# A change to a kernel

A Trainium2 kernel in Tile for eight cores. Each change is traced through the code before it is run; then its result is given, and at the end why.

## The inputs

From the reference program:

~~~python
D_MODEL = 2048
BATCH = 1
SEQ = 512
DEPTH = 1
GRID_W = 64
R_HEADS = 16
R_HEAD_DIM = 64
R_WIDTH = R_HEADS * R_HEAD_DIM
DECAY_LORA = 64
ICLR_LORA = 64
A_Q_HEADS = 16
A_KV_HEADS = 4
A_HEAD_DIM = 64
A_GROUP = A_Q_HEADS // A_KV_HEADS
A_WIDTH = A_Q_HEADS * A_HEAD_DIM
A_KV_WIDTH = A_KV_HEADS * A_HEAD_DIM
AXIS_DIM = A_HEAD_DIM // 2
Q_BLOCK = 128
ROPE_THETA = 10000.0
N_BRANCHES = 2
NORM_EPS = 1e-6
GN_EPS = 64e-5
SHIFT_SIZES = (R_WIDTH, R_WIDTH, R_WIDTH, 2 * DECAY_LORA, 2 * ICLR_LORA)
SHIFT_WIDTH = 3 * R_WIDTH + 2 * DECAY_LORA + 2 * ICLR_LORA
REST_SIZES = (R_WIDTH, A_WIDTH, A_KV_WIDTH, A_KV_WIDTH, A_WIDTH, N_BRANCHES * D_MODEL)
D_IN = SHIFT_WIDTH + 2 * R_WIDTH // 2 * 1 + 2 * A_WIDTH + 2 * A_KV_WIDTH + N_BRANCHES * D_MODEL - R_WIDTH + R_WIDTH // 1 * 0
kernel_name = "hybrid_rwkv7_axial_gqa_gated_block"
_first_inputs = setup_float32
_narrow_inputs = setup_float32
~~~

The reference program's inputs, by name, type and shape, before any split over the cores:

~~~text
x: bfloat16 [1, 512, 2048]
norm_g: bfloat16 [1, 2048]
w_in: bfloat16 [1, 2048, 11008]
shift_mu: bfloat16 [1, 2, 3328]
w0: bfloat16 [1, 2, 1024]
w_up: bfloat16 [1, 2, 64, 1024]
a0: bfloat16 [1, 2, 1024]
a_up: bfloat16 [1, 2, 64, 1024]
k_k: bfloat16 [1, 1024]
k_a: bfloat16 [1, 1024]
r_k: bfloat16 [1, 1024]
gn_w: bfloat16 [1, 1024]
gn_b: bfloat16 [1, 1024]
q_norm_g: bfloat16 [1, 64]
k_norm_g: bfloat16 [1, 64]
w_branch_rwkv: bfloat16 [1, 1024, 2048]
w_branch_attn: bfloat16 [1, 1024, 2048]
w_out: bfloat16 [1, 2048, 2048]
final_norm_g: bfloat16 [2048]
~~~

## The kernel

This version passes the check below. Parts that the changes do not touch are left out, as marked.

~~~python
# ... lines 1 to 8 stand in the diff
ALU = mybir.AluOpType
AX = mybir.AxisListType
ALL = ("core_a", "core_b", "hbm")
GROUPS = [list(range(8))]
T, D, KT = 512, 2048, 16
NC4 = 12
KDEC = float(np.exp(-0.5))
# ... lines 16 to 31 left out
def _constants():
    p = np.arange(128)
    ident = np.eye(128)
    blockones = (p[:, None] // 64 == p[None, :] // 64).astype(np.float64)
    center = ident - blockones / 64.0
    perm = np.zeros((128, 128))
# ... lines 38 to 41 left out
    dup = low * (p[:, None] == p[None, :] % 64)
    dperm = np.concatenate([perm[:, 0:64], perm[:, 0:64]], axis=1) * low
    ones64 = low * np.ones((128, 128))
    q = p % 64
    f = np.arange(64)
    masks = []
    for d in range(2):
        before = (q[:, None] < f[None, :]) if d == 0 else (q[:, None] > f[None, :])
        upto = before | (q[:, None] == f[None, :])
        after = (q[:, None] > f[None, :]) if d == 0 else (q[:, None] < f[None, :])
        masks += [-1.0 * before, 1.0 * upto, -1.0 * after]
    eye = (q[:, None] == f[None, :]).astype(np.float64)
    cb = np.concatenate([ident, blockones, center, perm, dup, dperm, ones64] + masks + [eye], axis=1)
# ... lines 55 to 58 left out
    cs = np.concatenate([np.cos(ang)[:, pair].T, np.sin(ang)[:, pair].T], axis=1)
    return cb.astype(ml_dtypes.bfloat16), cs.astype(np.float32)
def kernel(tc, ins, outs):
    nc = tc.nc
    V, A, G, PE, SP = nc.vector, nc.scalar, nc.gpsimd, nc.tensor, nc.sync
    x, w_in, out = ins["x"], ins["w_in"], outs[0]
    pid = nc.partition_id()
# ... lines 66 to 100 stand in the diff
            G.dma_start(out=prow[14 + i:15 + i, :], in_=ins[nm][0:1, :])
# ... lines 102 to 107 stand in the diff
            o = 0
            for col, c in parts:
                eng.dma_start(out=t[:, :, o:o + c],
                              in_=w_in[0, :, bass.ds(col, c)].rearrange("(k p) c -> p k c", p=128))
                o += c
            return t
        def load2(name, rows, nk=KT):
            ts = []
            for i in range(nk // 8):
                t = S([128, 8, 256], f"{name}{i}", tag="c4", bufs=NC4)
# ... lines 118 to 130 stand in the diff
        cs = S([128, 2 * T], "cs", F32, tag="PTc", bufs=1)
        SP.dma_start(out=cs[:], in_=cs_d[:, :])
        cosT, sinT = cs[:, 0:T], cs[:, T:2 * T]
        epsx = S([128, 1], "epsx", F32)
        V.memset(epsx[:], 1e-6)
        epsgn = S([128, 1], "epsgn", F32)
        V.memset(epsgn[:], 64e-5)
        ln220 = S([128, 1], "ln220", F32)
# ... lines 139 to 155 stand in the diff
        V.tensor_scalar(half[:, 4:5], pc(15), 0.5, None, ALU.mult)
        V.tensor_scalar(half[:, 5:6], pc(15), -0.5, 1.0, ALU.mult, ALU.add)
        qg8 = S([128, 1], "qg8", F32)
# ... lines 159 to 198 stand in the diff
                PE.matmul(ps_l[:, j, :], w_lora[k // 8][:, k % 8, 128 * j:128 * j + 128], hT[:, k, bass.ds(pid * 64 + (PADC - 1), 66)],
                          start=(k == 0), stop=(k == KT - 1))
        lsh = S([128, 2, 64], "lsh", F32)
        lown = S([128, 2, 64], "lown")
        lps = S([128, 2, 66], "lps", F32)
# ... lines 204 to 220 stand in the diff
        w_gr = load2("w_gr", w_in[0, :, bass.ds(pid * 256 + 6912, 256)])
        (wb_a,) = load2("wb_a", ins["w_branch_attn"][0], 8)
        (wb_r,) = load2("wb_r", ins["w_branch_rwkv"][0], 8)
        w_o = load2("w_o", ins["w_out"][0])
        xo = S([128, 4, 256], "xo")
# ... lines 226 to 313 stand in the diff
                V.tensor_tensor_scan(cum[:], smask[0][:], lw[:], 0.0, ALU.mult, ALU.add)
# ... lines 315 to 341 stand in the diff
        G.tensor_tensor(kes[:], kes[:], rb[:], ALU.mult)
        pcf = aux([128, T])
        PE.matmul(pcf[:], rkb[:], kes[:], start=True, stop=True)
        cvb = S([128, T], "cvb", F32)
        V.tensor_tensor(cvb[:], pcf[:], vb[:], ALU.mult)
        V.tensor_scalar(cvb[:], cvb[:], pc(18), None, ALU.add)
        vt = S([128, 4, 128], "vt")
        RH = [S([128, 2, 4, 2, 64], f"RH{d}") for d in range(2)]
        btt = [S([128, 4, 128], f"btt{d}") for d in range(2)]
        ktt = [S([128, 4, 128], f"ktt{d}") for d in range(2)]
        def tr4(srcs):
            p_ = aux([128, 4, 128], BF)
            for b in range(4):
                PE.transpose(p_[:, b, :], srcs(b), ident)
# ... lines 356 to 378 stand in the diff
        Qh = [S([128, 8, 64], f"Qh{d}", F32) for d in range(2)]
        units = [(h, b, cp) for b in range(4) for cp in range(2) for h in range(2)]
        dunits = [(h, b, cp) for h in range(2) for b in range(4) for cp in range(2)]
        AM, KM, NM, XT = [], [], [], []
        for d in range(2):
            ar_d, bt_d, kt_d = ar[d], bt[d], kt_[d]
            AM_d = S([128, 2, 4, 2, 64], f"AM{d}")
            KM_d = S([128, 2, 4, 2, 64], f"KM{d}")
            N_d = S([128, 2, 4, 64], f"N{d}")
            hs = lambda h: slice(64 * h, 64 * h + 64)
            pBA = [aux([128, 4, 2, 64]) for _ in range(2)]
# ... lines 390 to 392 left out
            for h in range(2):
                V.tensor_tensor(AM_d[:, h].rearrange("p b s t -> p b (s t)"), pBA[h][:].rearrange("p b s t -> p b (s t)"),
                                maskT[d].unsqueeze(1).to_broadcast([128, 4, 128]), ALU.mult)
            pAB = [aux([128, 4, 64]) for _ in range(2)]
            for h, b, cp in units:
                n = 2 * b + cp
                PE.matmul(pAB[h][hs(cp), b, :], ar_d[hs(h), 0, n, :], bt_d[hs(h), n * 64:n * 64 + 64], start=True, stop=True)
            for h in range(2):
                V.tensor_tensor(N_d[:, h], pAB[h][:], maskN[d].unsqueeze(1).to_broadcast([128, 4, 64]), ALU.mult)
            pKA = [aux([128, 4, 2, 64]) for _ in range(2)]
            for h, b, cp in units:
# ... lines 404 to 411 stand in the diff
            p_ = tr4(lambda b: bt_d[:, b * 128:(b + 1) * 128])
            A.copy(btt[d][:], p_[:])
            p_ = tr4(lambda b: kt_d[:, b * 128:(b + 1) * 128])
            A.copy(ktt[d][:], p_[:])
        hs = lambda h: slice(64 * h, 64 * h + 64)
        cur = []
        for d in range(2):
            X0 = S([128, 2, 4, 64], f"X{d}_0", tag=f"X{d}", bufs=2)
            V.tensor_tensor(X0[:].rearrange("p h b t -> p (h b) t"), AM[d][:, :, :, 0, :].rearrange("p h b t -> p (h b) t"),
                            eye.unsqueeze(1).to_broadcast([128, 8, 64]), ALU.add)
            cur.append((NM[d][:], AM[d][:, :, :, 0, :], X0))
        for j in range(5):
            for d in range(2):
                Pc, PTc, Xc = cur[d]
                pP = aux([128, 2, 4, 64])
                for h, b, cp in dunits:
                    PE.matmul(pP[hs(cp), h, b, :], PTc[hs(cp), h, b, :], Pc[hs(cp), h, b, :], start=True, stop=True)
                Pn = S([128, 2, 4, 64], f"P{d}_{j}", tag=f"P{d}", bufs=2)
                A.copy(Pn[:], pP[:])
                PTn = None
                if j < 4:
                    pPT = aux([128, 2, 4, 64])
# ... lines 434 to 440 stand in the diff
                    PE.matmul(pX[hs(cp), h, b, :], Pn[hs(cp), h, b, :], Xc[hs(cp), h, b, :], start=True, stop=True)
# ... lines 442 to 454 stand in the diff
                for b in range(4):
                    for cp in range(2):
                        PE.matmul(pW[hs(cp), b, :, :], XTd[hs(cp), h, b, :], RH[d][hs(cp), h, b, :, :], start=True, stop=True)
                if h == 0:
                    A.copy(WU[:, h], pW[:])
                else:
                    V.tensor_copy(WU[:, h], pW[:])
            pRP = [aux([128, 2, 4, 64]) for _ in range(2)]
            for b in range(4):
                for h in range(2):
                    for cp in range(2):
                        PE.matmul(pRP[cp][hs(h), 0, b, :], WU[hs(cp), h, b, 0, :], AM[d][hs(cp), h, b, 1, :], start=True, stop=True)
                        PE.matmul(pRP[cp][hs(h), 1, b, :], WU[hs(cp), h, b, 0, :], btt[d][hs(cp), b, hs(h)], start=True, stop=True)
            ar_v = ar[d][:, 1].rearrange("p (b c) t -> p b c t", c=2)
            Rp_v = Rp[d][:].rearrange("p (b c) t -> p b c t", c=2)
            PT_v = PTm[d][:].rearrange("p (b c) t -> p b c t", c=2)
            Qh_v = Qh[d][:].rearrange("p (b c) t -> p b c t", c=2)
            Ol_v = O_loc[d][:].rearrange("p (b c) t -> p b c t", c=2)
            dcol = 64 if d == 0 else 0
            Dc = E1[d][:, :, dcol:dcol + 1].rearrange("p (b c) o -> p b c o", c=2)
            for cp in range(2):
                V.tensor_tensor(PT_v[:, :, cp, :], eye.unsqueeze(1).to_broadcast([128, 4, 64]), pRP[cp][:, 1], ALU.subtract)
                V.tensor_tensor(Rp_v[:, :, cp, :], ar_v[:, :, cp, :], pRP[cp][:, 0], ALU.subtract)
            pQO = [aux([128, 2, 4, 64]) for _ in range(2)]
            for b in range(4):
                for h in range(2):
                    for cp in range(2):
                        U0 = WU[hs(cp), h, b, 1, :]
                        vv = vt[hs(cp), b, hs(h)]
                        PE.matmul(pQO[cp][hs(h), 0, b, :], btt[d][hs(cp), b, hs(h)], U0, start=True, stop=False)
                        PE.matmul(pQO[cp][hs(h), 0, b, :], ktt[d][hs(cp), b, hs(h)], vv, start=False, stop=True)
                        PE.matmul(pQO[cp][hs(h), 1, b, :], U0, AM[d][hs(cp), h, b, 1, :], start=True, stop=False)
                        PE.matmul(pQO[cp][hs(h), 1, b, :], vv, KM[d][hs(cp), h, b, 1, :], start=False, stop=True)
            for cp in range(2):
                V.tensor_tensor(Qh_v[:, :, cp, :], pQO[cp][:, 0], Dc[:, :, cp, :].to_broadcast([128, 4, 64]), ALU.mult)
                if d == 0:
                    A.copy(Ol_v[:, :, cp, :], pQO[cp][:, 1])
                else:
                    O0 = O_loc[0][:].rearrange("p (b c) t -> p b c t", c=2)
                    V.tensor_tensor(Ol_v[:, :, cp, :], pQO[cp][:, 1], O0[:, :, cp, :], ALU.add)
            order = list(range(8)) if d == 0 else list(range(7, -1, -1))
            V.tensor_copy(Sst[d][:, order[1], :], Qh[d][:, order[0], :])
            for i in range(1, 7):
                n, nx = order[i], order[i + 1]
                pS = aux([128, 64])
# ... lines 500 to 537 stand in the diff
            for k in range(8):
                PE.matmul(pm[:], wb_a[:, k, m * 128:(m + 1) * 128], oa_all[:, k, :], start=(k == 0), stop=(k == 7))
            V.tensor_tensor(ma[:, m, :], pm[:], sga[:, m, :], ALU.mult)
        pO = aux([128, 8, 64])
        for n in range(8):
            for h in range(2):
                ds_ = [d for d in range(2) if not (d == 0 and n == 0) and not (d == 1 and n == 7)]
                for i, d in enumerate(ds_):
                    PE.matmul(pO[hs(h), n, :], Sst[d][hs(h), n, :], Rp[d][hs(h), n, :], start=(i == 0), stop=(i == len(ds_) - 1))
        wkv = S([128, T], "wkv", tag="b1", bufs=8)
        V.tensor_tensor(wkv[:], pO[:].rearrange("p n t -> p (n t)"), O_loc[1][:].rearrange("p n t -> p (n t)"), ALU.add)
        pcn = aux([128, T])
        PE.matmul(pcn[:], center, wkv[:], start=True, stop=True)
        xsq = S([128, T], "xsq", tag="b1", bufs=8)
        A.activation(xsq[:], pcn[:], ACT.Square)
# ... lines 553 to 568 stand in the diff
            for m in range(2):
                for k in range(8):
                    PE.matmul(pm[:, m * 128:(m + 1) * 128], wb_r[:, k, m * 128:(m + 1) * 128], or_all[:, k, tok], start=(k == 0), stop=(k == 7))
            mr = S([128, 2, 128], f"mr{i}", F32, tag="f2", bufs=9)
# ... lines 573 to 583 stand in the diff
            V.tensor_tensor(y[:], py[:], xo[:, i, :], ALU.add)
            sy = S([128, 1], f"sy{i}", F32)
            A.activation(ys[:], y[:], ACT.Square, accum_out=sy[:])
# ... lines 587 to 598 stand in the diff
~~~

## The check

Each version is built for the chip and then run in the instruction-level simulator with its race detector on. The run must end, and the outputs must be finite and agree with the reference within bounds. A version can fail by a data race, a semaphore race, a deadlock, NaN or inf, wrong values, a read of memory that it has not written, or a refusal by the build. The simulator fills memory that was never written with NaN and refuses most reads of bytes that still belong to an earlier tile. Tile gives a tile its slot at its first write; tiles of one tag take their slots in the order in which the code first writes them, while other ready work may be reordered; a deadlock over slots is found when the kernel is built. The race detector takes semaphore waits and drains, with what follows from them, as order. Queue order serves between TensorE's matmuls and transposes, except in the row-tile case below; on another engine it does not order a compute instruction's write after an earlier compute instruction's read, whatever the distance. It also counts as data races, when nothing orders them, two engines on one PSUM bank and 32-partition quadrant, reads included; two matmuls from different row tiles of one tiling mode into one bank and quadrant; and two Pool instructions in which different Q7 cores both read or both write the same 16 partitions, the cores being counted from each operand's start partition. A wait on an engine's compute instruction covers its earlier compute instructions. Most reads of SBUF or PSUM bytes last written under another tensor's name are refused, padding included.

## Change 1, to the kernel above

~~~diff
--- before.py
+++ after.py
@@ -1,8 +1,10 @@
+from contextlib import ExitStack
 import numpy as np
 import ml_dtypes
 import concourse.bass as bass
 import concourse.tile as tile
 from concourse import mybir
+from concourse.masks import make_identity
 BF = mybir.dt.bfloat16
 F32 = mybir.dt.float32
 ACT = mybir.ActivationFunctionType
@@ -66,35 +68,36 @@
     cb_np, cs_np = _constants()
     cb_d = nc.inline_tensor(cb_np, name="cbt")
     cs_d = nc.inline_tensor(cs_np, name="cst")
-    with tc.sbuf_pool(name="sb", bufs=1) as sb, \
-         tc.psum_pool(name="mm", bufs=3) as mmp, \
-         tc.psum_pool(name="aux", bufs=5) as axp:
+    stack = ExitStack()
+    with stack:
+        sb = stack.enter_context(tc.sbuf_pool(name="sb", bufs=1))
+        mmp = stack.enter_context(tc.psum_pool(name="mm", bufs=2))
+        axp = stack.enter_context(tc.psum_pool(name="aux", bufs=4))
+        atp = stack.enter_context(tc.psum_pool(name="atp", bufs=2))
         def S(shape, name, dt=BF, tag=None, bufs=None):
             if tag is None:
                 return sb.tile(shape, dt, name=name)
             return sb.tile(shape, dt, name=name, tag=tag, bufs=bufs)
         def aux(shape, dt=F32):
             return axp.tile(shape, dt, name="aux", tag="aux")
+        def att(shape, dt=F32):
+            return atp.tile(shape, dt, name="att", tag="att")
+        A.preload_act_table_set("natural_log_exp_and_others")
         xt = [S([128, D], f"x{i}", tag="c4", bufs=NC4) for i in range(4)]
-        for i in range(4):
-            SP.dma_start(out=xt[i][:], in_=x[0, i * 128:(i + 1) * 128, :])
-        junk = S([128, D], "junk", tag="c4", bufs=NC4)
-        cb = S([128, cb_np.shape[1]], "cb")
-        G.dma_start(out=cb[:], in_=cb_d[:, :])
-        ident, blockones, center, perm = (cb[:, i * 128:(i + 1) * 128] for i in range(4))
-        dup, dperm, ones64 = (cb[0:64, i * 128:(i + 1) * 128] for i in range(4, 7))
-        m0 = 7 * 128
-        maskT = [cb[:, m0 + 192 * d: m0 + 192 * d + 128] for d in range(2)]
-        maskN = [cb[:, m0 + 192 * d + 128: m0 + 192 * d + 192] for d in range(2)]
-        eye = cb[:, m0 + 384: m0 + 448]
         prow_g = S([16, 128], "prow_g")
-        A.dma_start(out=prow_g[:], in_=ins["norm_g"][0, :].rearrange("(a p) -> a p", p=128))
         prow = S([21, 128], "prow")
         mu = ins["shift_mu"]
-        for j in range(3):
-            G.dma_start(out=prow[2 * j:2 * j + 2, :], in_=mu[0, :, bass.ds(pid * 128 + 1024 * j, 128)])
-        for j in range(2):
-            G.dma_start(out=prow[6 + 2 * j:8 + 2 * j, :], in_=mu[0, :, 3072 + 128 * j:3200 + 128 * j])
+        ident0 = S([128, 128], "ident0")
+        make_identity(nc, ident0[:])
+        with tc.manual_schedule(engines={mybir.EngineType.SP}):
+            for i in range(4):
+                SP.dma_start(out=xt[i][:], in_=x[0, i * 128:(i + 1) * 128, :])
+                if i == 0:
+                    SP.dma_start(out=prow_g[:], in_=ins["norm_g"][0, :].rearrange("(a p) -> a p", p=128))
+        for i in range(2):
+            m3 = mu[0, i, 0:3072].rearrange("(j r c) -> j r c", j=3, r=8)
+            G.dma_start(out=prow[3 * i:3 * i + 3, :], in_=m3[:, bass.ds(pid, 1), :].rearrange("j r c -> j (r c)"))
+            G.dma_start(out=prow[6 + 2 * i:8 + 2 * i, :], in_=mu[0, i, 3072:3328].rearrange("(j c) -> j c", j=2))
         G.dma_start(out=prow[10:12, :], in_=ins["w0"][0])
         G.dma_start(out=prow[12:14, :], in_=ins["a0"][0])
         for i, nm in enumerate(["k_k", "k_a", "r_k", "gn_w", "gn_b"]):
@@ -102,6 +105,8 @@
         for j, nm in enumerate(["q_norm_g", "k_norm_g"]):
             for e in range(2):
                 G.dma_start(out=prow[19 + j:20 + j, 64 * e:64 * e + 64], in_=ins[nm][0:1, :])
+        junk = S([128, 1024], "junk", tag="c4", bufs=NC4)
+        junk2 = S([128, 1024], "junk2", tag="c4", bufs=NC4)
         def loadw(name, parts, eng=SP):
             n = sum(c for _, c in parts)
             t = S([128, KT, n], name, tag="c4", bufs=NC4)
@@ -118,13 +123,21 @@
                 SP.dma_start(out=t[:], in_=rows[i * 1024:(i + 1) * 1024].rearrange("(k p) c -> p k c", p=128))
                 ts.append(t)
             return ts
-        w_r = loadw("w_r", [(pid * 128, 128)])
+        w_lora = load2("w_lora", w_in[0, :, 3072:3328])
         w_k = loadw("w_k", [(pid * 128 + 1024, 128)])
-        w_lora = load2("w_lora", w_in[0, :, 3072:3328])
-        w_v = loadw("w_v", [(pid * 128 + 2048, 128)])
         upw = S([128, 2, 128], "upw")
         SP.dma_start(out=upw[:, 0, :], in_=ins["w_up"][0].rearrange("d r c -> (d r) c"))
         SP.dma_start(out=upw[:, 1, :], in_=ins["a_up"][0].rearrange("d r c -> (d r) c"))
+        w_r = loadw("w_r", [(pid * 128, 128)])
+        cb = S([128, cb_np.shape[1]], "cb")
+        SP.dma_start(out=cb[:], in_=cb_d[:, :])
+        ident, blockones, center, perm = (cb[:, i * 128:(i + 1) * 128] for i in range(4))
+        dup, dperm, ones64 = (cb[0:64, i * 128:(i + 1) * 128] for i in range(4, 7))
+        m0 = 7 * 128
+        maskT = [cb[:, m0 + 192 * d: m0 + 192 * d + 128] for d in range(2)]
+        maskN = [cb[:, m0 + 192 * d + 128: m0 + 192 * d + 192] for d in range(2)]
+        eye = cb[:, m0 + 384: m0 + 448]
+        w_v = loadw("w_v", [(pid * 128 + 2048, 128)])
         w_q = loadw("w_q", [(pid * 128 + 4352, 128)])
         kvh = pid // 2
         w_kv = loadw("w_kv", [(kvh * 64 + 5376, 64), (kvh * 64 + 5632, 64)])
@@ -139,17 +152,48 @@
         V.memset(ln220[:], float(10.0 * np.log(2.0)))
         gT = S([128, 16], "gT", F32)
         pg = aux([128, 16], BF)
-        PE.transpose(pg[:], prow_g[:], ident[0:16, 0:16])
+        PE.transpose(pg[:], prow_g[:], ident0[0:16, 0:16])
         V.tensor_copy(gT[:], pg[:])
+        PADC = 2
+        hT = S([128, KT, T + 2 * PADC], "hT", tag="hT", bufs=1)
+        G.memset(hT[:, :, 0:PADC], 0.0)
+        G.memset(hT[:, :, T + PADC:], 0.0)
+        ssx = S([128, 4, 2], "ssx", F32)
+        rsx = S([128, 4], "rsx", F32)
+        for i in range(4):
+            A.activation(junk[:], xt[i][:, 0:1024], ACT.Square, accum_out=ssx[:, i, 0:1])
+            V.scalar_tensor_tensor(junk2[:], xt[i][:, 1024:2048], 1.0, xt[i][:, 1024:2048], ALU.mult, ALU.mult, accum_out=ssx[:, i, 1:2])
+            V.tensor_tensor(rsx[:, i:i + 1], ssx[:, i, 0:1], ssx[:, i, 1:2], ALU.add)
+            A.activation(rsx[:, i:i + 1], rsx[:, i:i + 1], ACT.Ln, scale=1.0 / D, bias=epsx[:])
+            A.activation(rsx[:, i:i + 1], rsx[:, i:i + 1], ACT.Exp, scale=-0.5)
+            V.tensor_scalar(xt[i][:], xt[i][:], rsx[:, i:i + 1], None, ALU.mult)
+            lo = PADC + i * 128
+            for g in range(2):
+                pt = aux([128, 8, 128], BF)
+                for k8 in range(8):
+                    k = g * 8 + k8
+                    PE.transpose(pt[:, k8, :], xt[i][:, k * 128:(k + 1) * 128], ident0[:])
+                if g == 0:
+                    V.tensor_tensor(hT[:, 0:8, lo:lo + 128], pt[:],
+                                    gT[:, 0:8].unsqueeze(2).to_broadcast([128, 8, 128]), ALU.mult)
+                else:
+                    for k8 in range(8):
+                        k = g * 8 + k8
+                        A.activation(hT[:, k, lo:lo + 128], pt[:, k8, :], ACT.Copy, scale=gT[:, k:k + 1])
+        def proj(ps, w, lo, n, c0_=0, cn=128):
+            for k in range(KT):
+                PE.matmul(ps, w[:, k, c0_:c0_ + cn] if not isinstance(w, list) else w[k // 8][:, k % 8, c0_:c0_ + cn], hT[:, k, PADC + lo:PADC + lo + n], start=(k == 0), stop=(k == KT - 1))
+        def mmt():
+            return mmp.tile([128, T], F32, name="mm", tag="mm")
         par = S([128, 21], "par", F32)
-        pp = aux([128, 22], BF)
-        PE.transpose(pp[:, 0:21], prow[:], ident[0:21, 0:21])
+        pp = att([128, 22], BF)
+        PE.transpose(pp[:, 0:21], prow[:], ident0[0:21, 0:21])
         V.tensor_copy(par[:], pp[:, 0:21])
         def pc(i):
             return par[:, i:i + 1]
         c0 = S([128, 5], "c0", F32)
-        pr = par[:, 0:10].rearrange("p (j i) -> p j i", i=2)
-        V.tensor_tensor(c0[:], pr[:, :, 0], pr[:, :, 1], ALU.add)
+        V.tensor_tensor(c0[:, 0:3], par[:, 0:3], par[:, 3:6], ALU.add)
+        V.tensor_tensor(c0[:, 3:5], par[:, 6:8], par[:, 8:10], ALU.add)
         V.tensor_scalar(c0[:], c0[:], -1.0, 1.0, ALU.mult, ALU.add)
         half = S([128, 6], "half", F32)
         V.tensor_scalar(half[:, 0:4], par[:, 10:14], 0.5, None, ALU.mult)
@@ -159,40 +203,6 @@
         V.tensor_scalar(qg8[:], pc(19), 0.125, None, ALU.mult)
         rkb = S([128, 128], "rkb")
         V.tensor_scalar(rkb[:], blockones, pc(16), None, ALU.mult)
-        PADC = 2
-        hT = S([128, KT, T + 2 * PADC], "hT", tag="hT", bufs=1)
-        V.memset(hT[:, :, 0:PADC], 0.0)
-        V.memset(hT[:, :, T + PADC:], 0.0)
-        ssx = S([128, 4], "ssx", F32)
-        rsx = S([128, 4], "rsx", F32)
-        for th in range(2):
-            for i in (2 * th, 2 * th + 1):
-                A.activation(junk[:], xt[i][:], ACT.Square, accum_out=ssx[:, i:i + 1])
-                A.activation(rsx[:, i:i + 1], ssx[:, i:i + 1], ACT.Ln, scale=1.0 / D, bias=epsx[:])
-                A.activation(rsx[:, i:i + 1], rsx[:, i:i + 1], ACT.Exp, scale=-0.5)
-                V.tensor_scalar(xt[i][:], xt[i][:], rsx[:, i:i + 1], None, ALU.mult)
-            for g in range(4):
-                pt = aux([128, 4, 256], BF)
-                for k4 in range(4):
-                    k = g * 4 + k4
-                    for i2 in range(2):
-                        PE.transpose(pt[:, k4, i2 * 128:(i2 + 1) * 128], xt[2 * th + i2][:, k * 128:(k + 1) * 128], ident)
-                lo = PADC + th * 256
-                if g % 2 == 0:
-                    V.tensor_tensor(hT[:, g * 4:g * 4 + 4, lo:lo + 256], pt[:],
-                                    gT[:, g * 4:g * 4 + 4].unsqueeze(2).to_broadcast([128, 4, 256]), ALU.mult)
-                else:
-                    for k4 in range(4):
-                        k = g * 4 + k4
-                        A.activation(hT[:, k, lo:lo + 256], pt[:, k4, :], ACT.Copy, scale=gT[:, k:k + 1])
-        def proj(ps, w, lo, n, c0_=0, cn=128):
-            for k in range(KT):
-                PE.matmul(ps, w[:, k, c0_:c0_ + cn] if not isinstance(w, list) else w[k // 8][:, k % 8, c0_:c0_ + cn], hT[:, k, PADC + lo:PADC + lo + n], start=(k == 0), stop=(k == KT - 1))
-        def mmt():
-            return mmp.tile([128, T], F32, name="mm", tag="mm")
-        ps_rkv = [mmt() for _ in range(3)]
-        for ps, w in zip(ps_rkv, (w_r, w_k, w_v)):
-            proj(ps[:, 0:256], w, 0, 256)
         ps_l = aux([128, 2, 66])
         for j in range(2):
             for k in range(KT):
@@ -204,17 +214,32 @@
         V.tensor_copy(lps[:], ps_l[:])
         for j in range(2):
             V.tensor_scalar(lsh[:, j, :], lps[:, j, 1:65], c0[:, 3 + j:4 + j], None, ALU.mult)
-            V.scalar_tensor_tensor(lsh[:, j, :], lps[:, j, 0:64], pc(6 + 2 * j), lsh[:, j, :], ALU.mult, ALU.add)
-            V.scalar_tensor_tensor(lsh[:, j, :], lps[:, j, 2:66], pc(7 + 2 * j), lsh[:, j, :], ALU.mult, ALU.add)
+            V.scalar_tensor_tensor(lsh[:, j, :], lps[:, j, 0:64], pc(6 + j), lsh[:, j, :], ALU.mult, ALU.add)
+            V.scalar_tensor_tensor(lsh[:, j, :], lps[:, j, 2:66], pc(8 + j), lsh[:, j, :], ALU.mult, ALU.add)
         A.activation(lown[:, 0, :], lsh[:, 0, :], ACT.Tanh)
         V.tensor_copy(lown[:, 1, :], lsh[:, 1, :])
-        def gather(dst, src, pattern):
-            with tc.collective(replica_groups=GROUPS, shared_outs=[dst], sems=1) as cc:
-                (recv,) = cc.sems
-                cc.remote_dma_broadcast_einops(dst, src, remote_sem=recv, repeat=pattern)
-                cc.wait_inc(recv, 16, acquire=[dst])
         lall = S([128, 8, 128], "lall")
-        gather(lall[:], lown[:].rearrange("p j t -> p (j t)"), "R p f -> S p R f")
+        oa_all = S([128, 8, T], "oa_all")
+        PAT = "R p f -> S p R f"
+        with tc.collective(replica_groups=GROUPS, shared_outs=[lall[:], oa_all[:]], sems=2) as cc1:
+            cc1.remote_dma_broadcast_einops(lall[:], lown[:].rearrange("p j t -> p (j t)"), remote_sem=cc1.sems[0], repeat=PAT)
+            cc1.wait_inc(cc1.sems[0], 16, acquire=[lall[:]])
+        sh = [S([128, T], f"sh{j}", F32, tag="f2", bufs=9) for j in range(3)]
+        shb = [S([128, T], f"shb{j}") for j in range(3)]
+        for j, w in ((1, w_k), (0, w_r), (2, w_v)):
+            ps = mmt()
+            proj(ps[:], w, 0, T)
+            A.activation(sh[j][:], ps[:], ACT.Copy, scale=c0[:, j:j + 1])
+            V.scalar_tensor_tensor(sh[j][:, 1:T], ps[:, 0:T - 1], pc(j), sh[j][:, 1:T], ALU.mult, ALU.add)
+            V.scalar_tensor_tensor(shb[j][:, 0:T - 1], ps[:, 1:T], pc(3 + j), sh[j][:, 0:T - 1], ALU.mult, ALU.add)
+            V.tensor_copy(shb[j][:, T - 1:T], sh[j][:, T - 1:T])
+        rb, kb, vb = shb
+        ksqr = S([128, T], "ksqr", tag="b1", bufs=8)
+        A.activation(ksqr[:], kb[:], ACT.Square, scale=pc(14))
+        inv = [S([128, T], f"inv{i}", F32, tag="f2", bufs=9) for i in range(3)]
+        pkk = aux([128, T])
+        PE.matmul(pkk[:], blockones, ksqr[:], start=True, stop=True)
+        V.tensor_scalar(inv[0][:], pkk[:], 1e-24, None, ALU.max)
         w_zr = loadw("w_zr", [(pid * 128 + 3328, 128)])
         w_za = loadw("w_za", [(pid * 128 + 5888, 128)])
         w_ga = load2("w_ga", w_in[0, :, bass.ds(pid * 256 + 8960, 256)])
@@ -226,88 +251,34 @@
         SP.dma_start(out=xo[:], in_=x[0, :, bass.ds(pid * 256, 256)].rearrange("(i p) c -> p i c", p=128))
         gf = S([128, 256], "gf")
         SP.dma_start(out=gf[:], in_=ins["final_norm_g"][:].unsqueeze(0).to_broadcast([128, 256]))
-        yp = [S([128, T + 2], f"yp{j}", F32, tag="f2", bufs=9) for j in range(3)]
-        sh = [S([128, T], f"sh{j}", F32, tag="f2", bufs=9) for j in range(3)]
-        shb = [S([128, T], f"shb{j}") for j in range(3)]
-        for j, w in enumerate((w_r, w_k, w_v)):
-            proj(ps_rkv[j][:, 256:512], w, 256, 256)
-            V.memset(yp[j][:, 0:1], 0.0)
-            V.memset(yp[j][:, T + 1:T + 2], 0.0)
-            A.copy(yp[j][:, 1:T + 1], ps_rkv[j][:])
-            A.activation(sh[j][:], ps_rkv[j][:], ACT.Copy, scale=c0[:, j:j + 1])
-            V.scalar_tensor_tensor(sh[j][:], yp[j][:, 0:T], pc(2 * j), sh[j][:], ALU.mult, ALU.add)
-            V.scalar_tensor_tensor(shb[j][:], yp[j][:, 2:T + 2], pc(2 * j + 1), sh[j][:], ALU.mult, ALU.add)
-        rb, kb, vb = shb
-        ps_q = mmt()
-        proj(ps_q[:], w_q, 0, T)
-        qg = S([128, T], "qg", tag="b1", bufs=8)
-        qsq = S([128, T], "qsq", tag="b1", bufs=8)
-        A.activation(qsq[:], ps_q[:], ACT.Square)
-        A.activation(qg[:], ps_q[:], ACT.Copy, scale=qg8[:])
-        ps_kv = mmt()
-        proj(ps_kv[:], w_kv, 0, T)
-        kg = S([64, T], "kg", tag="b1", bufs=8)
-        ksq = S([64, T], "ksq", tag="b1", bufs=8)
-        va = S([128, T], "va")
-        A.activation(ksq[:], ps_kv[0:64, :], ACT.Square)
-        A.activation(kg[:], ps_kv[0:64, :], ACT.Copy, scale=par[0:64, 20:21])
-        V.tensor_copy(va[64:128, :], ps_kv[64:128, :])
-        kkr = S([128, T], "kkr", tag="b1", bufs=8)
-        ksqr = S([128, T], "ksqr", tag="b1", bufs=8)
-        V.tensor_scalar(kkr[:], kb[:], pc(14), None, ALU.mult)
-        V.tensor_tensor(ksqr[:], kkr[:], kkr[:], ALU.mult)
-        inv = [S([128, T], f"inv{i}", F32, tag="f2", bufs=9) for i in range(3)]
-        for i, (lhs, sq) in enumerate(((blockones, ksqr[:]), (blockones, qsq[:]), (ones64, ksq[:]))):
-            p_ = aux([128, T])
-            PE.matmul(p_[:], lhs, sq, start=True, stop=True)
-            if i == 0:
-                V.tensor_scalar(inv[i][:], p_[:], 1e-24, None, ALU.max)
-                A.activation(inv[i][:], inv[i][:], ACT.Ln, scale=float(2.0 ** 20))
-                A.activation(inv[i][:], inv[i][:], ACT.Exp, scale=-0.5, bias=ln220[:])
-            else:
-                A.activation(inv[i][:], p_[:], ACT.Ln, scale=1.0 / 64, bias=epsx[:])
-                A.activation(inv[i][:], inv[i][:], ACT.Exp, scale=-0.5)
-        kkn = S([128, T], "kkn")
-        V.tensor_tensor(kkn[:], kkr[:], inv[0][:], ALU.mult)
-        rot = []
-        for i, (lhs1, lhs2, src, nm) in enumerate(((None, perm, qg, "q"), (dup, dperm, kg, "k"))):
-            t1 = S([128, T], f"rt1{nm}", F32, tag="f2", bufs=9)
-            t2 = S([128, T], f"rt2{nm}", F32, tag="f2", bufs=9)
-            ro = S([128, T], f"ro{nm}")
-            if lhs1 is None:
-                V.tensor_tensor(t1[:], src[:], cosT, ALU.mult)
-            else:
-                p1 = aux([128, T])
-                PE.matmul(p1[:], lhs1, src[:], start=True, stop=True)
-                V.tensor_tensor(t1[:], p1[:], cosT, ALU.mult)
-            p2 = aux([128, T])
-            PE.matmul(p2[:], lhs2, src[:], start=True, stop=True)
-            V.tensor_tensor(t2[:], p2[:], sinT, ALU.mult)
-            G.tensor_tensor(t1[:], t1[:], t2[:], ALU.add)
-            V.tensor_tensor(ro[:], t1[:], inv[1 + i][:], ALU.mult)
-            rot.append(ro)
-        qr, kr = rot
-        vat = S([128, 4, 64], "vat")
-        pv = aux([128, 4, 64], BF)
-        for c in range(4):
-            PE.transpose(pv[:, c, :], va[64:128, c * 128:(c + 1) * 128], ident[64:128, 64:128])
-        V.tensor_copy(vat[:], pv[:])
         smask = [S([128, T], f"smask{d}") for d in range(2)]
         for d in range(2):
-            V.memset(smask[d][:], 1.0)
+            G.memset(smask[d][:], 1.0)
             edge = 0 if d == 0 else 63
-            V.memset(smask[d][:].rearrange("p (n t) -> p n t", t=64)[:, :, edge:edge + 1], 0.0)
-        ar, bt, kt_, E1, keff = [], [], [], [], []
+            G.memset(smask[d][:].rearrange("p (n t) -> p n t", t=64)[:, :, edge:edge + 1], 0.0)
+        ar, bt, kt_, E1, keff, lws, thas = [], [], [], [], [], [], []
+        v3 = lambda t: t[:].rearrange("p (n t) -> p n t", t=64)
         for d in range(2):
             rows = slice(64 * d, 64 * d + 64)
             pw = aux([128, T])
             PE.matmul(pw[:].rearrange("p (r t) -> p r t", r=8), upw[rows, 0, :], lall[rows, :, 0:64], start=True, stop=True)
+            lw = S([128, T], f"lw{d}", F32, tag="f2", bufs=9)
+            A.activation(lw[:], pw[:], ACT.Tanh, scale=0.5, bias=half[:, d:d + 1])
+            lws.append(lw)
+        for d in range(2):
+            rows = slice(64 * d, 64 * d + 64)
             pa = aux([128, T])
             PE.matmul(pa[:].rearrange("p (r t) -> p r t", r=8), upw[rows, 1, :], lall[rows, :, 64:128], start=True, stop=True)
-            lw = S([128, T], f"lw{d}", F32, tag="f2", bufs=9)
-            A.activation(lw[:], pw[:], ACT.Tanh, scale=0.5, bias=half[:, d:d + 1])
             tha = S([128, T], f"tha{d}", tag="b1", bufs=8)
-            A.activation(tha[:], pa[:], ACT.Tanh, scale=0.5, bias=half[:, 2 + d:3 + d])
+            last_tanh = A.activation(tha[:], pa[:], ACT.Tanh, scale=0.5, bias=half[:, 2 + d:3 + d])
+            thas.append(tha)
+        A.preload_act_table_set("natural_log_exp_and_others")
+        A.activation(inv[0][:], inv[0][:], ACT.Ln, scale=float(2.0 ** 20))
+        A.activation(inv[0][:], inv[0][:], ACT.Exp, scale=-0.5, bias=ln220[:])
+        kkn = S([128, T], "kkn")
+        V.scalar_tensor_tensor(kkn[:], kb[:], pc(14), inv[0][:], ALU.mult, ALU.mult)
+        for d in range(2):
+            lw, tha = lws[d], thas[d]
             V.tensor_scalar(lw[:], lw[:], -0.5 * KDEC, -0.5 * KDEC, ALU.mult, ALU.add)
             cum = S([128, T], f"cum{d}", F32, tag="f2", bufs=9)
             if d == 0:
@@ -315,27 +286,25 @@
             else:
                 V.tensor_tensor_scan(cum[:, ::-1], smask[1][:, ::-1], lw[:, ::-1], 0.0, ALU.mult, ALU.add)
             e1 = S([128, 8, 65], f"e1{d}")
-            cum3 = cum[:].rearrange("p (n t) -> p n t", t=64)
             o = 1 if d == 0 else 0
-            V.memset(e1[:, :, 64 * d:64 * d + 1], 1.0)
-            A.activation(e1[:, :, o:o + 64], cum3, ACT.Exp)
+            G.memset(e1[:, :, 64 * d:64 * d + 1], 1.0)
+            A.activation(e1[:, :, o:o + 64], v3(cum), ACT.Exp)
             e2 = S([128, T], f"e2{d}", tag="b1", bufs=8)
             A.activation(e2[:], cum[:], ACT.Exp, scale=-1.0)
             inc, exc = e1[:, :, o:o + 64], e1[:, :, 1 - o:65 - o]
             ar_d = S([128, 2, 8, 64], f"ar{d}")
-            v3 = lambda t: t[:].rearrange("p (n t) -> p n t", t=64)
-            V.tensor_tensor(ar_d[:, 0], v3(kkn), exc, ALU.mult)
-            V.tensor_tensor(ar_d[:, 1], v3(rb), inc, ALU.mult)
             sg = S([128, T], f"sg{d}", tag="b1", bufs=8)
             V.tensor_scalar(sg[:], tha[:], 0.5, 0.5, ALU.mult, ALU.add)
             bt_d = S([128, T], f"bt{d}")
             V.tensor_tensor(sg[:], sg[:], kkn[:], ALU.mult)
             V.tensor_tensor(bt_d[:], sg[:], e2[:], ALU.mult)
+            V.tensor_tensor(ar_d[:, 0], v3(kkn), exc, ALU.mult)
+            V.tensor_tensor(ar_d[:, 1], v3(rb), inc, ALU.mult)
             ke = S([128, T], f"ke{d}")
-            V.tensor_scalar(ke[:], tha[:], half[:, 4:5], half[:, 5:6], ALU.mult, ALU.add)
-            V.tensor_tensor(ke[:], ke[:], kb[:], ALU.mult)
+            G.tensor_scalar(ke[:], tha[:], half[:, 4:5], half[:, 5:6], ALU.mult, ALU.add)
+            G.tensor_tensor(ke[:], ke[:], kb[:], ALU.mult)
             kt_d = S([128, T], f"kt{d}")
-            V.tensor_tensor(kt_d[:], ke[:], e2[:], ALU.mult)
+            (V if d == 0 else G).tensor_tensor(kt_d[:], ke[:], e2[:], ALU.mult)
             ar.append(ar_d); bt.append(bt_d); kt_.append(kt_d); E1.append(e1); keff.append(ke)
         kes = S([128, T], "kes", tag="b1", bufs=8)
         G.tensor_tensor(kes[:], keff[0][:], keff[1][:], ALU.add)
@@ -356,23 +325,6 @@
             return p_
         p_ = tr4(lambda b: vb[:, b * 128:(b + 1) * 128])
         A.copy(vt[:], p_[:])
-        PT = S([128, 2, 4, T], "PT", tag="PTc", bufs=1)
-        for qt in range(4):
-            for e in range(2):
-                rows = slice(64 * e, 64 * e + 64)
-                psc = aux([128, T])
-                PE.matmul(psc[:], qr[rows, qt * 128:(qt + 1) * 128], kr[rows, :], start=True, stop=True)
-                nm = sb.tile([128, 1], F32, name=f"nm{qt}{e}")
-                V.tensor_reduce(nm[:], psc[:], AX.X, ALU.max, negate=True)
-                pe_ = S([128, T], f"pe{qt}{e}", tag="pe", bufs=3)
-                sm = sb.tile([128, 1], F32, name=f"sm{qt}{e}")
-                A.activation(pe_[:], psc[:], ACT.Exp, bias=nm[:], accum_out=sm[:])
-                V.reciprocal(sm[:], sm[:])
-                V.tensor_scalar(pe_[:], pe_[:], sm[:], None, ALU.mult)
-                p_ = aux([128, 4, 128], BF)
-                for c in range(4):
-                    PE.transpose(p_[:, c, :], pe_[:, c * 128:(c + 1) * 128], ident)
-                A.copy(PT[:, e, :, qt * 128:(qt + 1) * 128], p_[:])
         O_loc = [S([128, 8, 64], f"oloc{d}", F32) for d in range(2)]
         Rp = [S([128, 8, 64], f"Rp{d}") for d in range(2)]
         PTm = [S([128, 8, 64], f"PTm{d}") for d in range(2)]
@@ -404,8 +356,9 @@
                 n = 2 * b + cp
                 PE.matmul(pKA[h][hs(cp), b, :, :], kt_d[hs(h), n * 64:n * 64 + 64], ar_d[hs(h), :, n, :], start=True, stop=True)
             for h in range(2):
-                V.tensor_tensor(KM_d[:, h].rearrange("p b s t -> p b (s t)"), pKA[h][:].rearrange("p b s t -> p b (s t)"),
-                                maskT[d].unsqueeze(1).to_broadcast([128, 4, 128]), ALU.mult)
+                A.copy(KM_d[:, h], pKA[h][:])
+                kv_ = KM_d[:, h].rearrange("p b s t -> p b (s t)")
+                G.tensor_tensor(kv_, kv_, maskT[d].unsqueeze(1).to_broadcast([128, 4, 128]), ALU.mult)
             AM.append(AM_d); KM.append(KM_d); NM.append(N_d)
             p_ = tr4(lambda b: ar_d[:, 0, 2 * b:2 * b + 2, :].rearrange("p n t -> p (n t)"))
             A.copy(RH[d][:, :, :, 0, :].rearrange("p h b k -> p b h k"), p_[:].rearrange("p b (h k) -> p b h k", h=2))
@@ -434,7 +387,7 @@
                     for h, b, cp in dunits:
                         PE.matmul(pPT[hs(cp), h, b, :], Pc[hs(cp), h, b, :], PTc[hs(cp), h, b, :], start=True, stop=True)
                     PTn_t = S([128, 2, 4, 64], f"PT{d}_{j}", tag=f"PT{d}", bufs=2)
-                    A.copy(PTn_t[:], pPT[:])
+                    (A.copy if d == 0 else V.tensor_copy)(PTn_t[:], pPT[:])
                     PTn = PTn_t[:]
                 pX = aux([128, 2, 4, 64])
                 for h, b, cp in dunits:
@@ -442,13 +395,14 @@
                 Xn = S([128, 2, 4, 64], f"X{d}_{j + 1}", tag=f"X{d}", bufs=2)
                 V.tensor_tensor(Xn[:], pX[:], Xc[:], ALU.add)
                 cur[d] = (Pn[:], PTn, Xn)
-        Sst = [S([128, 8, 64], f"Sst{d}") for d in range(2)]
-        for d in range(2):
-            XTd = cur[d][2]
+        for d in range(2):
             pZ = aux([128, 2, 4, 64])
             for h, b, cp in dunits:
                 PE.matmul(pZ[hs(cp), h, b, :], KM[d][hs(cp), h, b, 0, :], vt[hs(cp), b, hs(h)], start=True, stop=True)
             A.copy(RH[d][:, :, :, 1, :], pZ[:])
+        Sst = [S([128, 8, 64], f"Sst{d}") for d in range(2)]
+        for d in range(2):
+            XTd = cur[d][2]
             WU = S([128, 2, 4, 2, 64], f"WU{d}")
             for h in range(2):
                 pW = aux([128, 4, 2, 64])
@@ -500,38 +454,90 @@
                 for h in range(2):
                     PE.matmul(pS[hs(h), :], PTm[d][hs(h), n, :], Sst[d][hs(h), n, :], start=True, stop=True)
                 V.scalar_tensor_tensor(Sst[d][:, nx, :], pS[:], E1[d][:, n, dcol:dcol + 1], Qh[d][:, n, :], ALU.mult, ALU.add)
-        def silu_half(ps, nm):
-            th = S([128, T], "th" + nm, tag="b1", bufs=8)
-            z = S([128, T], "z" + nm, tag="b1", bufs=8)
-            s = S([128, T], "s" + nm)
-            A.activation(th[:], ps[:], ACT.Tanh, scale=0.5)
-            A.activation(z[:], ps[:], ACT.Copy, scale=0.5)
-            V.scalar_tensor_tensor(s[:], th[:], 1.0, z[:], ALU.add, ALU.mult)
-            return s
-        ps = mmt()
-        proj(ps[:], w_za, 0, T)
-        sza = silu_half(ps, "a")
-        ps = mmt()
-        proj(ps[:], w_zr, 0, T)
-        szr = silu_half(ps, "r")
-        sgate = []
-        for nm, w in (("ga", w_ga), ("gr", w_gr)):
-            g_ = S([128, 2, T], "g" + nm)
-            for m in range(2):
-                ps = mmt()
-                proj(ps[:], w, 0, T, c0_=m * 128)
-                A.activation(g_[:, m, :], ps[:], ACT.Tanh, scale=0.5)
-            V.tensor_scalar(g_[:], g_[:], 0.5, 0.5, ALU.mult, ALU.add)
-            sgate.append(g_)
-        sga, sgr = sgate
-        po = aux([128, T])
+        ps_q = mmt()
+        proj(ps_q[:], w_q, 0, T)
+        qg = S([128, T], "qg", tag="b1", bufs=8)
+        qsq = S([128, T], "qsq", tag="b1", bufs=8)
+        A.activation(qsq[:], ps_q[:], ACT.Square)
+        A.activation(qg[:], ps_q[:], ACT.Copy, scale=qg8[:])
+        ps_kv = mmt()
+        proj(ps_kv[:], w_kv, 0, T)
+        kg = S([64, T], "kg", tag="b1", bufs=8)
+        ksq = S([64, T], "ksq", tag="b1", bufs=8)
+        va = S([128, T], "va")
+        A.activation(ksq[:], ps_kv[0:64, :], ACT.Square)
+        A.activation(kg[:], ps_kv[0:64, :], ACT.Copy, scale=par[0:64, 20:21])
+        V.tensor_copy(va[64:128, :], ps_kv[64:128, :])
+        for i, (lhs, sq) in ((1, (blockones, qsq)), (2, (ones64, ksq))):
+            p_ = att([128, T])
+            PE.matmul(p_[:], lhs, sq[:], start=True, stop=True)
+            if i == 1:
+                A.preload_act_table_set("natural_log_exp_and_others")
+            A.activation(inv[i][:], p_[:], ACT.Ln, scale=1.0 / 64, bias=epsx[:])
+            A.activation(inv[i][:], inv[i][:], ACT.Exp, scale=-0.5)
+        rot = []
+        for i, (lhs1, lhs2, src, nm) in enumerate(((None, perm, qg, "q"), (dup, dperm, kg, "k"))):
+            t1 = S([128, T], f"rt1{nm}", F32, tag="f2", bufs=9)
+            t2 = S([128, T], f"rt2{nm}", F32, tag="f2", bufs=9)
+            ro = S([128, T], f"ro{nm}")
+            if lhs1 is None:
+                V.tensor_tensor(t1[:], src[:], cosT, ALU.mult)
+            else:
+                p1 = att([128, T])
+                PE.matmul(p1[:], lhs1, src[:], start=True, stop=True)
+                V.tensor_tensor(t1[:], p1[:], cosT, ALU.mult)
+            p2 = att([128, T])
+            PE.matmul(p2[:], lhs2, src[:], start=True, stop=True)
+            V.tensor_tensor(t2[:], p2[:], sinT, ALU.mult)
+            G.tensor_tensor(t1[:], t1[:], t2[:], ALU.add)
+            V.tensor_tensor(ro[:], t1[:], inv[1 + i][:], ALU.mult)
+            rot.append(ro)
+        qr, kr = rot
+        vat = S([128, 4, 64], "vat")
+        pv = att([128, 4, 64], BF)
+        for c in range(4):
+            PE.transpose(pv[:, c, :], va[64:128, c * 128:(c + 1) * 128], ident[64:128, 64:128])
+        V.tensor_copy(vat[:], pv[:])
+        PT = S([128, 2, 4, T], "PT", tag="PTc", bufs=1)
+        for qt in range(4):
+            for e in range(2):
+                rows = slice(64 * e, 64 * e + 64)
+                psc = att([128, T])
+                PE.matmul(psc[:], qr[rows, qt * 128:(qt + 1) * 128], kr[rows, :], start=True, stop=True)
+                nm = sb.tile([128, 1], F32, name=f"nm{qt}{e}")
+                V.tensor_reduce(nm[:], psc[:], AX.X, ALU.max, negate=True)
+                pe_ = S([128, T], f"pe{qt}{e}", tag="pe", bufs=3)
+                sm = sb.tile([128, 1], F32, name=f"sm{qt}{e}")
+                A.activation(pe_[:], psc[:], ACT.Exp, bias=nm[:], accum_out=sm[:])
+                V.reciprocal(sm[:], sm[:])
+                V.tensor_scalar(pe_[:], pe_[:], sm[:], None, ALU.mult)
+                p_ = att([128, 4, 128], BF)
+                for c in range(4):
+                    PE.transpose(p_[:, c, :], pe_[:, c * 128:(c + 1) * 128], ident)
+                A.copy(PT[:, e, :, qt * 128:(qt + 1) * 128], p_[:])
+        zs = S([128, 6, T], "zs")
+        for i, (w, c) in enumerate(((w_za, 0), (w_zr, 0), (w_ga, 0), (w_ga, 128), (w_gr, 0), (w_gr, 128))):
+            ps = mmt()
+            proj(ps[:], w, 0, T, c0_=c)
+            if i % 2 == 0:
+                A.activation(zs[:, i, :], ps[:], ACT.Copy, scale=0.5)
+            else:
+                V.tensor_scalar(zs[:, i, :], ps[:], 0.5, None, ALU.mult)
+        gts = S([128, 6, T], "gts")
+        A.activation(gts[:], zs[:], ACT.Tanh)
+        for i in range(2):
+            V.scalar_tensor_tensor(gts[:, i, :], gts[:, i, :], 1.0, zs[:, i, :], ALU.add, ALU.mult)
+        V.tensor_scalar(gts[:, 2:6, :], gts[:, 2:6, :], 0.5, 0.5, ALU.mult, ALU.add)
+        sza, szr = gts[:, 0, :], gts[:, 1, :]
+        sga, sgr = gts[:, 2:4], gts[:, 4:6]
+        po = att([128, T])
         for c in range(4):
             for e in range(2):
                 PE.matmul(po[hs(e), :], vat[:, c, :], PT[:, e, c, :], start=(c == 0), stop=(c == 3))
         oa = S([128, T], "oa")
-        V.tensor_tensor(oa[:], po[:], sza[:], ALU.mult)
-        oa_all = S([128, 8, T], "oa_all")
-        gather(oa_all[:], oa[:], "R p f -> S p R f")
+        V.tensor_tensor(oa[:], po[:], sza, ALU.mult)
+        cc1.remote_dma_broadcast_einops(oa_all[:], oa[:], remote_sem=cc1.sems[1], repeat=PAT)
+        cc1.wait_inc(cc1.sems[1], 16, acquire=[oa_all[:]])
         ma = S([128, 2, T], "ma")
         for m in range(2):
             pm = mmt()
@@ -553,16 +559,24 @@
         pvr = aux([128, T])
         PE.matmul(pvr[:], blockones, xsq[:], start=True, stop=True)
         grs = S([128, T], "grs", F32, tag="f2", bufs=9)
+        A.preload_act_table_set("natural_log_exp_and_others")
         A.activation(grs[:], pvr[:], ACT.Ln, scale=1.0 / 64, bias=epsgn[:])
         A.activation(grs[:], grs[:], ACT.Exp, scale=-0.5)
         gnv = S([128, T], "gnv", F32, tag="f2", bufs=9)
         V.tensor_tensor(gnv[:], pcn[:], grs[:], ALU.mult)
         V.scalar_tensor_tensor(gnv[:], gnv[:], pc(17), cvb[:], ALU.mult, ALU.add)
         orr = S([128, T], "orr")
-        V.tensor_tensor(orr[:], gnv[:], szr[:], ALU.mult)
+        V.tensor_tensor(orr[:], gnv[:], szr, ALU.mult)
+        W2 = 258
         or_all = S([128, 8, T], "or_all", tag="hT", bufs=1)
-        gather(or_all[:], orr[:], "R p f -> S p R f")
-        W2 = 258
+        mg_all = [S([128, 8, 256], f"mgall{i}", tag="c4", bufs=NC4) for i in range(4)]
+        yall = [S([128, 8, W2], f"yall{i}", tag="c4", bufs=NC4) for i in range(4)]
+        cc2_cm = tc.collective(replica_groups=GROUPS, shared_outs=[t[:] for t in [or_all] + mg_all + yall], sems=9)
+        cc2 = stack.enter_context(cc2_cm)
+        def gather2(i, dst, src):
+            cc2.remote_dma_broadcast_einops(dst, src, remote_sem=cc2.sems[i], repeat=PAT)
+            cc2.wait_inc(cc2.sems[i], 16, acquire=[dst])
+        gather2(0, or_all[:], orr[:])
         for i in range(4):
             tok = slice(i * 128, (i + 1) * 128)
             pm = mmt()
@@ -573,11 +587,12 @@
             mg = S([128, 2, 128], f"mg{i}")
             V.tensor_tensor(mr[:], pm[:, 0:256].rearrange("p (m t) -> p m t", m=2), sgr[:, :, tok], ALU.mult)
             V.tensor_tensor(mg[:], mr[:], ma[:, :, tok], ALU.add)
-            mg_all = S([128, 8, 256], f"mgall{i}", tag="c4", bufs=NC4)
-            gather(mg_all[:], mg[:].rearrange("p m t -> p (m t)"), "R p f -> S p R f")
+            gather2(1 + i, mg_all[i][:], mg[:].rearrange("p m t -> p (m t)"))
+        for i in range(4):
+            tok = slice(i * 128, (i + 1) * 128)
             py = aux([128, 256])
             for k in range(KT):
-                PE.matmul(py[:], mg_all[:, k // 2, (k % 2) * 128:(k % 2) * 128 + 128], w_o[k // 8][:, k % 8, :], start=(k == 0), stop=(k == KT - 1))
+                PE.matmul(py[:], mg_all[i][:, k // 2, (k % 2) * 128:(k % 2) * 128 + 128], w_o[k // 8][:, k % 8, :], start=(k == 0), stop=(k == KT - 1))
             y = S([128, 256], f"y{i}", F32, tag="f2", bufs=9)
             ys = S([128, 256], f"ys{i}", F32, tag="f2", bufs=9)
             msg = S([128, W2], f"msg{i}")
@@ -587,12 +602,14 @@
             V.tensor_copy(msg[:, 256:257], sy[:])
             V.tensor_tensor(msg[:, 257:258], sy[:], msg[:, 256:257], ALU.subtract)
             V.tensor_tensor(msg[:, 0:256], y[:], gf[:], ALU.mult)
-            yall = S([128, 8, W2], f"yall{i}", tag="c4", bufs=NC4)
-            gather(yall[:], msg[:], "R p f -> S p R f")
+            gather2(5 + i, yall[i][:], msg[:])
+        A.preload_act_table_set("natural_log_exp_and_others")
+        for i in range(4):
+            tok = slice(i * 128, (i + 1) * 128)
             st = S([128, 1], f"st{i}", F32)
-            V.tensor_reduce(st[:], yall[:, :, 256:258], AX.XY, ALU.add)
+            V.tensor_reduce(st[:], yall[i][:, :, 256:258], AX.XY, ALU.add)
             A.activation(st[:], st[:], ACT.Ln, scale=1.0 / D, bias=epsx[:])
             A.activation(st[:], st[:], ACT.Exp, scale=-0.5)
             fo = S([128, 8, 256], f"fo{i}", tag="c4", bufs=NC4)
-            V.tensor_scalar(fo[:], yall[:, :, 0:256], st[:], None, ALU.mult)
+            V.tensor_scalar(fo[:], yall[i][:, :, 0:256], st[:], None, ALU.mult)
             SP.dma_start(out=out[0, tok, :].rearrange("p (r c) -> p r c", r=8), in_=fo[:])
~~~

### Trace

1. The diff, in order.
   - Pools: the PSUM pools go from mm 3 + aux 5 to mm 2 + aux 4 + atp 2, entered on an ExitStack.
   - Constants: a new `ident0`, `prow` rows regrouped, `cb` loaded later on SP.
   - Tag `c4`: `junk` shrinks, `junk2` is added, weights are loaded in a new order.
   - Norm: one loop per token tile, `ssx` becomes [128,4,2], parameter columns are renumbered.
   - `cc1`: one collective with two semaphores for `lall` and `oa_all`; the second send comes after the `with`.
   - Shift: `yp` is dropped and PSUM is read at offsets.
   - `kkr` is dropped, `kkn` is fused; memsets, `ke` and one `kt` move to Pool; the KM mask is applied in place on Pool.
   - Attention moves after the state chain and uses `att`.
   - Gates: `sa`, `sr`, `gga`, `ggr` become `zs` and `gts`, each [128,6,T].
   - `cc2`: nine semaphores for `or_all`, `mg_all`, `yall`; the tail is split into three loops.

2. PSUM. 2 + 4 + 2 = 8 banks. `pt` [128,8,128] bf16 is 2048 B, one bank. Does any aux group need more than four tiles at once? `pBA`, `pAB`, `pKA`, `pRP` and `pQO` are pairs, each emptied before the next pair is consumed. `pcn` is held to `gnv` together with `pvr`: two. In `att`, `psc` and the transposed `p_` are two. It closes.

3. Tag `c4`, 12 slots. First writes in code order: xt0–3 (1–4), w_lora0–1 (5–6), w_k, w_r, w_v, w_q, w_kv (7–11), `junk` (12), `junk2` (13). Does `junk2` deadlock? Freeing xt0 needs the transposes, which need `rsx`, hence `ssx[:, 0, 1:2]`, hence `junk2`: that route is a cycle. But `junk` has only the four `ACT.Square` writes, and each reads just `xt[i]` after its DMA. The Squares for i = 1, 2, 3 are ready before `Ln` of i = 0 and may be moved ahead, so `junk` is freed and `junk2` takes its slot. It closes, given that reordering.

4. Later `c4`. w_q and w_kv remain live, and ten more weights (w_zr, w_za, two w_ga, two w_gr, wb_a, wb_r, two w_o) make 12. At `cc2`, wb_r and two w_o plus eight shared tiles are 11. `fo0` to `fo3` then follow as wb_r, `mg_all` and `yall` are freed. `or_all` shares `hT`, whose last reader is the gate projections, ahead of it. It closes.

5. Tags `f2` and `b1`. `f2`: sh1, sh0, sh2, inv0, lw0, lw1, cum0, cum1, with sh freed after `shb`; later inv1, inv2 and four `rt` tiles make six. `b1`: ksqr, tha0, tha1, e20, sg0, e21, sg1, kes fill eight at most. It closes.

6. Parameters. `prow[3 * i:3 * i + 3]` gets j = 0..2 of `mu[0, i]` at j·1024 + pid·128, so the previous-token coefficient is `pc(j)` and the next-token one `pc(3 + j)`. The lora rows are 6 + 2i + j, read as `pc(6 + j)` and `pc(8 + j)`. `c0` adds columns 0:3 to 3:6 and 6:8 to 8:10. At t = 0 only `ps[0]` and `ps[1]` contribute. At t = 511 `sh[511]` holds `ps[511]` and `ps[510]`, copied to `shb`. The values close.

7. Operands. The shift instructions have one PSUM and one SBUF tensor. Pool's new operands (`tha`, `half`, `ke`, `e2`, `KM_d`, `smask` among them) are all SBUF. `KM_d` is copied by ScalarE before Pool multiplies it, a dependency on one tile. Raw KM entries stay finite: with a decay exponent of at most 0.61 per step over 64 steps, the factor is about e^39.

8. `cc1`. `cc1.remote_dma_broadcast_einops(oa_all[:], ...)` runs after its `with` has closed. Is that allowed, and is `cc1.sems[1]` still owned? No printed line shows what the exit does, and the Trainium skill does not say. It remains open and is not counted as a finding.

9. Space. `zs` and `gts` are 6·512·2 = 6144 B each, 12288 B together. The removed `sa`, `sr` (1024 each) and `gga`, `ggr` (2048 each) return 6144. `ident0` adds 256. `yp` at 514 fp32 made each `f2` slot 2056, padded to 2080; now 2048, nine slots saving 288. Net growth is 6112 B per partition. Was there room for it?

10. Tagged slots after the change. c4: `yall` is 8·258·2 = 4128, times 12 = 49536. hT 16·516·2 = 16512. PTc 8192. b1 8192. f2 18432. pe 3072. P0, P1, PT0, PT1, X0, X1, two each of 1024 = 12288. Sum 116224.

11. Single tiles.
    - cb 2688, upw 512, shb 3072, smask 2048, e1 2112, ar 4096, bt 2048, ke 2048, kt 2048, kkn 1024, cvb 2048, vt 1024, RH 4096, btt 2048, ktt 2048: 32960.
    - O_loc 4096, Rp 2048, PTm 2048, Qh 4096: 12288.
    - AM 4096, KM 4096, N 2048, WU 4096, Sst 2048: 16384.
    - lall 2048, oa_all 8192, va 1024, ro 2048, vat 512: 13824.
    - zs and gts 12288.
    - oa 1024, ma 2048, orr 1024, xo 2048, gf 512, mg 2048, msg 2176: 10880.
    - prow, prow_g, ident0, rkb 1024; lsh, lown, lps 1312; gT, par, c0, half, ssx, rsx and four constants 416; nm, sm, sy, st 768: 3520.
    
    Sum 102144.

12. Total 116224 + 102144 = 218368 B per partition. The Trainium skill's SBUF page gives 224 KiB active less 16 KiB of DMA-descriptor scratch, 208 KiB = 212992 B. The overrun is 5376 B. Cross-check: the earlier kernel is 218368 − 6112 = 212256 B, which fits with 736 B spare, so the sum agrees with a kernel that builds. Padding cannot explain the excess: it comes to well under 1.5 KiB. Every untagged tile here has a name of its own and so its own slot in the `bufs=1` pool, and no printed line lets `zs` or `gts` share one.

13. Ranking. The space shortage is met while the kernel is built, on every schedule, before any run. The use of `cc1` after its exit is second and undecided. Deadlock over `junk2` closed in step 3, and no value fault was found. The forecast is that the build refuses the kernel for lack of SBUF. The doubt left is whether the build reserves the full 16 KiB of scratch.

Verdict before the run: the build refuses it (chance of passing: 32 in 100).

### Result

The version was refused by the build.

~~~text
ValueError: Not enough space for pool "sb" with 213.25 kb per partition, max_allocated=0 in MemoryType.SB. There was 207.8740234375 kb per partition left
Pool allocated at kernel.py:85
~~~

## Trying a fix

Steps 9 and 12 found this fault: the 213.25 kb wanted by pool "sb" is step 12's 218368 B, against 207.8740234375 kb (212863 B) left. A repair must free 5505 B; `zs` holds 6144 B, though only its first two rows are read after the Tanh.

~~~diff
--- before.py
+++ after.py
@@ -516,14 +516,15 @@
                     PE.transpose(p_[:, c, :], pe_[:, c * 128:(c + 1) * 128], ident)
                 A.copy(PT[:, e, :, qt * 128:(qt + 1) * 128], p_[:])
-        zs = S([128, 6, T], "zs")
+        gts = S([128, 6, T], "gts")
         for i, (w, c) in enumerate(((w_za, 0), (w_zr, 0), (w_ga, 0), (w_ga, 128), (w_gr, 0), (w_gr, 128))):
             ps = mmt()
             proj(ps[:], w, 0, T, c0_=c)
             if i % 2 == 0:
-                A.activation(zs[:, i, :], ps[:], ACT.Copy, scale=0.5)
+                A.activation(gts[:, i, :], ps[:], ACT.Copy, scale=0.5)
             else:
-                V.tensor_scalar(zs[:, i, :], ps[:], 0.5, None, ALU.mult)
-        gts = S([128, 6, T], "gts")
-        A.activation(gts[:], zs[:], ACT.Tanh)
+                V.tensor_scalar(gts[:, i, :], ps[:], 0.5, None, ALU.mult)
+        zs = S([128, 2, T], "zs", tag="f2", bufs=9)
+        V.tensor_copy(zs[:], gts[:, 0:2, :])
+        A.activation(gts[:], gts[:], ACT.Tanh)
         for i in range(2):
             V.scalar_tensor_tensor(gts[:, i, :], gts[:, i, :], 1.0, zs[:, i, :], ALU.add, ALU.mult)
~~~

The halves now go into `gts`, two rows are saved in a 2048 B slot of tag `f2`, and one Tanh runs in place. The pool falls by 6144 B to 212224 B, 639 B below the limit. By then the `sh`, `lw` and `cum` slots are free, so `f2` has room. What remains is what the refusal hid: `cc1` used after its `with`, and `junk2` waiting for the slot of `junk`. Chance of passing: 64 in 100.

The patched version passed the check.

The pass confirms that a saving of 6144 B brings pool "sb" within the space left, and that neither `cc1` used after its `with` nor `junk2` fails the check; the patched version was not run on a chip. The patch cures the fault. It gives up a little freedom: Tanh now waits for a VectorE copy, which itself waits for a slot of `f2`.

## Why change 1 failed

The rule that decides the case is that every untagged tile of the `bufs=1` pool that has a name of its own has its own bytes for the whole kernel, dead or live, while tiles of one tag share slots. Before the change the gates took 6144 B in `sa`, `sr`, `gga` and `ggr`, with half-values passing through tag `b1`. The earlier kernel, by the same sum, needs 212256 B and fits with 607 B spare.

On a chip. The build refuses this version, so no program exists and nothing reaches a chip.

The trace in hindsight. The forecast was right. Step 12 decided it, on the totals of steps 9 to 11.

False numbers in step 12: "208 KiB = 212992 B" as the space available, where the build had 212863 B, 129 B less; "The overrun is 5376 B", truly 5505 B; "fits with 736 B spare", truly 607 B.

The sum assumed that the left-out lines hold no further untagged tile; its equality with the pool size in the message bears that out. The result settles step 13's doubt about the scratch: slightly more than 16 KiB is withheld. Step 8's send through `cc1` after its `with`, and step 3's `junk2` with 12 `c4` slots, stand unchanged in the patched version, which passed, so neither fails the check.

To carry over. When a change adds untagged tiles to a nearly full `bufs=1` pool, add up all tagged slots and single tiles in padded bytes and compare with the space the build leaves, here 129 B below the 208 KiB that the SBUF page suggests.
